# A change to a kernel

A Trainium2 kernel in Tile. Each change is traced through the code before it is run; then its result is given, and at the end why.

## The inputs

From the reference program:

~~~python
D_MODEL = 1024
BATCH = 1
SEQ = 1024
DEPTH = 1
D_MIX = D_MODEL
D_RWKV = D_MIX // 2
D_CONV = D_MIX - D_RWKV
HEAD_DIM = 64
N_RWKV_HEADS = D_RWKV // HEAD_DIM
N_CONV_GROUPS = D_CONV // HEAD_DIM
W_LORA = 32
A_LORA = 32
V_LORA = 32
G_LORA = 96
CONV_WIDTH = 31
FFN_CONV_WIDTH = 3
D_FF = 2816
GLU_COLS = 2 * D_CONV
RWKV_COLS = 3 * D_RWKV + W_LORA + A_LORA + G_LORA
COLS_FIRST = GLU_COLS + RWKV_COLS
COLS_REST = COLS_FIRST + V_LORA
RMS_EPS = 1e-6
LN_EPS = 1e-5
GN_EPS = 64e-5
kernel_name = "rwkv7_conformer_hymba_convffn_trunk"
_drawn_inputs = setup_inputs
def setup_inputs(seed: int = 0) -> dict:
    key = jax.random.key(seed)
    ks = iter(jax.random.split(key, 40))
    f32 = jnp.float32
    def nrm(shape, scale):
        return jax.random.normal(next(ks), shape, f32) * scale
    def unif(shape, lo, hi):
        return jax.random.uniform(next(ks), shape, f32, lo, hi)
    L, Lr = DEPTH, DEPTH - 1
    return {
        "x": nrm((BATCH, SEQ, D_MODEL), 1.0),
        "w_in_first": nrm((D_MODEL, COLS_FIRST), D_MODEL ** -0.5),
        "mu_first": unif((RWKV_COLS,), 0.0, 1.0),
        "w_in_rest": nrm((Lr, D_MODEL, COLS_REST), D_MODEL ** -0.5),
        "mu_rest": unif((Lr, RWKV_COLS + V_LORA), 0.0, 1.0),
        "vres_v0": nrm((Lr, D_RWKV), 0.5),
        "vres_up": nrm((Lr, V_LORA, D_RWKV), 0.1),
        "decay_w0": unif((L, D_RWKV), -6.0, 1.0),
        "decay_up": nrm((L, W_LORA, D_RWKV), 0.1),
        "iclr_a0": nrm((L, D_RWKV), 0.5),
        "iclr_up": nrm((L, A_LORA, D_RWKV), 0.1),
        "gate_up": nrm((L, G_LORA, D_RWKV), G_LORA ** -0.5),
        "k_k": 0.85 + nrm((L, D_RWKV), 0.05),
        "k_a": 1.0 + nrm((L, D_RWKV), 0.05),
        "r_k": nrm((L, N_RWKV_HEADS, HEAD_DIM), 0.1),
        "lnx_g": 1.0 + nrm((L, D_RWKV), 0.05),
        "lnx_b": nrm((L, D_RWKV), 0.01),
        "cconv_w": nrm((L, CONV_WIDTH, D_CONV), CONV_WIDTH ** -0.5),
        "cconv_b": nrm((L, D_CONV), 0.01),
        "cln_g": 1.0 + nrm((L, D_CONV), 0.05),
        "cln_b": nrm((L, D_CONV), 0.01),
        "w_out": nrm((L, D_MIX, D_MODEL), D_MIX ** -0.5),
        "norm_pre_mix": 1.0 + nrm((L, D_MODEL), 0.05),
        "norm_post_mix": 1.0 + nrm((L, D_MODEL), 0.05),
        "norm_pre_ffn": 1.0 + nrm((L, D_MODEL), 0.05),
        "norm_post_ffn": 1.0 + nrm((L, D_MODEL), 0.05),
        "ffn_up": nrm((L, D_MODEL, 2 * D_FF), D_MODEL ** -0.5),
        "ffn_conv_w": nrm((L, FFN_CONV_WIDTH, 2 * D_FF), FFN_CONV_WIDTH ** -0.5),
        "ffn_conv_b": nrm((L, 2 * D_FF), 0.01),
        "ffn_down": nrm((L, D_FF, D_MODEL), D_FF ** -0.5),
    }
def setup_inputs(seed=0):
    import zlib
    import numpy as np
    out = dict(_drawn_inputs(seed))
    spreads = {}
    factors = {'decay_up': 3.732, 'lnx_b': 8.0, 'cconv_b': 4.803, 'cln_b': 8.0, 'ffn_conv_b': 7.022}
    for name, (base, spread) in spreads.items():
        noise = np.random.default_rng([zlib.crc32(name.encode()), seed]).standard_normal(out[name].shape)
        drawn = base * np.exp(spread * noise) if base else spread * noise
        out[name] = __import__('jax').numpy.asarray(drawn.astype(out[name].dtype))
    for name, factor in factors.items():
        out[name] = (out[name] * factor).astype(out[name].dtype)
    return out
~~~

## The kernel

This version passes the check below. Parts that the changes do not touch are left out, as marked.

~~~python
import math
from contextlib import ExitStack, contextmanager
from itertools import cycle
from types import SimpleNamespace
import numpy as np
import concourse.bacc as bacc
import concourse.bass as bass
import concourse.mybir as mybir
import concourse.tile as tile
from concourse.bass_utils import run_bass_kernel_spmd
F32 = mybir.dt.float32
F32R = mybir.dt.float32r
BF16 = mybir.dt.bfloat16
AF = mybir.ActivationFunctionType
ALU = mybir.AluOpType
AX = mybir.AxisListType
PSUM = bass.MemoryType.PSUM
DRAM = bass.MemoryType.DRAM
P = 128
SEQ = 1024
D = 1024
KT = D // P
HALF = 512
QUARTER = 256
CH = 64
NCH = QUARTER // CH
NH = 8
D_RWKV = 512
D_CONV = 512
W_LORA = 32
A_LORA = 32
G_LORA = 96
CONV_W = 31
D_FF = 2816
FT = D_FF // P
HT = FT // 2
GLU = 2 * D_CONV
RMS_EPS = 1e-6
LN_EPS = 1e-5
GN_EPS = 64e-5
HELD = 5
DECAY = math.exp(-0.5)
BUFS = {"v": 2, "gd": 1, "pt": 6, "kk": 1, "l8": 5, "ca": 6, "ck": 6, "r": 2,
        "mixr": 1, "co": 4, "po": 1, "c": 4, "t2": 2}
EARLY, KEPT = 12, 8
JOINT = 10
PLAIN = FT - JOINT
PRIO = {"first": -1000, "top": 100000, "rwkv": 1000, "norm": 200000, "conv": 300000, "proj": 400000}
PARAMS = [
    ("mu_r", 4), ("mu_k", 4), ("mu_v", 4), ("mu_wa", 1), ("mu_g", 1),
    ("k_k", 4), ("k_a", 4), ("r_k", 4), ("lnx_g", 4), ("lnx_b", 4),
    ("w0", 4), ("a0", 4), ("cb", 4), ("cln_g", 4), ("cln_b", 4),
    ("pre_mix", 8), ("pre_ffn", 8), ("cw", 4 * CONV_W),
    ("fw", 3 * 2 * FT), ("fb", 2 * FT),
]
POFF = {}
_o = 0
for _n, _c in PARAMS:
    POFF[_n] = _o
    _o += _c
NPAR = _o
CONSTS = [("ident", 128), ("blk", 128), ("mask", 65), ("scan", 256)]
COFF = {}
_o = 0
for _n, _c in CONSTS:
    COFF[_n] = (_o, _o + _c)
    _o += _c
NCONST = _o
def constants():
    c = np.zeros((P, NCONST), np.float32)
    def put(name, v):
        c[:, COFF[name][0]:COFF[name][1]] = v
    i = np.arange(P)
    put("ident", np.eye(P))
    put("blk", (i[:, None] // 64) == (i[None, :] // 64))
    put("mask", (i[:, None] % CH) <= np.arange(-1, CH)[None, :])
    put("scan", (np.arange(QUARTER) % CH != 0)[None, :])
    return c
class Trunk:
    def __init__(self, ctx, tc, a):
        self.ctx, self.tc, self.nc, self.a = ctx, tc, tc.nc, a
        self.at = dict(PRIO)
        self.n = 0
        self.low_pool = True
    def nm(self, s):
        self.n += 1
        return f"{s}_{self.n}"
    @contextmanager
    def stream(self, name):
        old, self.tc.cur_priority = self.tc.cur_priority, self.at[name]
        yield
        self.at[name], self.tc.cur_priority = self.tc.cur_priority, old
    def bank(self, tag="pb"):
        return self.psum.tile([P, 512], F32, tag=tag, bufs=self.banks[tag], name=self.nm(tag))
    def tl(self, tag, shape, dt=F32):
        return self.mix.tile(shape, dt, tag=tag, bufs=BUFS[tag], name=self.nm(tag))
    def par(self, name, j, n=P):
        c = POFF[name] + j
        return self.params[:n, c:c + 1]
    def con(self, name):
        return self.const[:, COFF[name][0]:COFF[name][1]]
    def mm(self, out, lhsT, rhs, start=True, stop=True, skip=False):
        return self.nc.tensor.matmul(out, lhsT, rhs, start=start, stop=stop, skip_group_check=skip)
    def after(self, i, first):
        self.tc.add_manual_dep(
            i.ins, first.ins.name,
            mybir.DependencyInfo(mybir.DependencyClass.NoSync, mybir.DependencyReason.DATA),
            reason="the bank's first matmul clears it")
    def chain(self, ins):
        for a, b in zip(ins, ins[1:]):
            self.after(b, a)
    def transpose(self, out, in_, n=P):
        self.nc.tensor.transpose(out, in_, self.con("ident")[:n, :n])
    def rstd(self, out, ssum, scale, eps, tag="var"):
        n = out.shape[1]
        v = self.small.tile([P, 8], F32, tag=tag, bufs=2, name=self.nm("var"))
        self.nc.vector.tensor_scalar(v[:, :n], ssum, scale, eps, ALU.mult, ALU.add)
        self.nc.gpsimd.tensor_tensor(out, v[:, :n], self.mhalf[:, :n], ALU.pow)
    def split(self, hi, lo, src, pool=False):
        eng = self.nc.gpsimd if pool else self.nc.vector
        return self.nc.scalar.copy(hi, src), eng.tensor_tensor(lo, src, hi.bitcast(F32), ALU.subtract)
    def weight(self, src, shape, home=None, held=None, kept=None):
        with self.tc.high_priority():
            raw = (self.f2p.tile(shape, F32, tag="f2", name=self.nm("wr")) if held is self.hp else
                   self.wp.tile(shape, F32, tag="wr", bufs=3, name=self.nm("wr")))
            self.load = self.nc.sync.dma_start(raw, src)
            if held:
                hi, lo = self.pair("w", held)
            elif home:
                hi, lo = (home[0].tile(shape, F32R, tag=t, bufs=BUFS[t], name=self.nm("wm")) for t in home[1:])
            else:
                hi, lo = (self.wp.tile(shape, F32R, tag=t, bufs=2, name=self.nm(t)) for t in ("wh", "wl"))
            if kept and kept[0]:
                self.nc.scalar.copy(hi, raw)
                self.nc.sync.dma_start(lo.bitcast(F32), kept[1])
            else:
                self.low = self.split(hi, lo, raw, self.low_pool)[1]
        if kept and not kept[0]:
            self.nc.sync.dma_start(kept[1], lo.bitcast(F32))
        return hi, lo
    def setup(self):
        nc, tc, ctx, a = self.nc, self.tc, self.ctx, self.a
        pool = lambda name, **kw: ctx.enter_context(tc.tile_pool(name=name, bufs=1, **kw))
        self.cp = pool("const")
        self.small = ctx.enter_context(tc.tile_pool(name="small", bufs=4))
        self.wp = ctx.enter_context(tc.tile_pool(name="wp", bufs=1))
        self.hp = ctx.enter_context(tc.tile_pool(name="hp", bufs=2 * KT))
        self.dp = pool("dram", space=DRAM)
        self.rowp = pool("rowp")
        self.psum = pool("psum", space=PSUM)
        cp = self.cp
        self.params = cp.tile([P, NPAR], F32, name="params")
        self.const = cp.tile([P, NCONST], F32, name="const")
        with self.stream("first"):
            nc.sync.dma_start(self.const[:, :P], a["consts"][:, :P])
        nc.sync.dma_start(self.params, a["params"])
        nc.sync.dma_start(self.const[:, P:], a["consts"][:, P:])
        self.mhalf = cp.tile([P, 8], F32, name="mhalf")
        nc.gpsimd.memset(self.mhalf, -0.5)
        self.mixd = self.dp.tile([SEQ, D], F32, name="mixd")
        self.early = self.dp.tile([EARLY, P, HALF], F32, name="early")
        self.x1d = self.dp.tile([SEQ, D], F32, name="x1d")
        self.ssq = cp.tile([P, 8, 4], F32, name="ssq")
        self.lows = self.dp.tile([22, 2, P, 4, P], F32, name="lows")
        self.sums = self.dp.tile([4, HT, P, 512], F32, name="sums")
        self.plain = self.dp.tile([PLAIN, P, HALF], F32, name="plain")
        self.usums = self.dp.tile([4, P, 512], F32, name="usums")
        self.ecarry = cp.tile([P, 2, EARLY, 2], F32, name="ecarry")
    def setup_mixer(self, ctx):
        nc, tc, a = self.nc, self.tc, self.a
        pool = lambda name, bufs=1: ctx.enter_context(tc.tile_pool(name=name, bufs=bufs))
        cp = pool("mconst")
        self.mix = pool("mix")
        self.banks = {"pb": 2, "pc": 1, "pe": 2}
        self.xs = [self.psum.tile([P, 512], F32, name=f"xs{g}") for g in range(2)]
        self.wa = cp.tile([P, HALF], F32, name="wa")
        self.dw = cp.tile([P, 16 + 1024], F32, name="dw")
        nc.gpsimd.memset(self.dw[0:64, 528:1040], 0.0)
        self.Y = self.psum.tile([P, 512], F32, name="Y")
        self.lora = cp.tile([G_LORA, D_RWKV], F32, name="lora")
        nc.sync.dma_start(self.lora, a["lora"][:G_LORA, 2])
        self.lw = cp.tile([96, 2, D_RWKV], F32R, name="lw")
        for e in range(2):
            raw = self.wp.tile([P, D_RWKV], F32, tag="wr", bufs=3, name=self.nm("wr"))
            nc.sync.dma_start(raw, a["lora"][:, e])
            nc.scalar.copy(self.lw[:, e], raw[0:96])
            low = self.lw[64:96, e]
            nc.gpsimd.tensor_tensor(low, raw[64:96], low.bitcast(F32), ALU.subtract)
        self.lx = cp.tile([96, 2, QUARTER], F32R, name="lx")
        n = POFF["k_k"]
        self.omu = cp.tile([P, n], F32, name="omu")
        nc.vector.tensor_scalar(self.omu, self.params[:, :n], -1.0, 1.0, ALU.mult, ALU.add)
        self.hw0 = cp.tile([P, 8], F32, name="hw0")
        nc.vector.tensor_scalar(self.hw0, self.params[:, POFF["w0"]:POFF["w0"] + 8], 0.5, None, ALU.mult)
        self.ka = cp.tile([P, 8], F32, name="ka")
        ka = self.params[:, POFF["k_a"]:POFF["k_a"] + 4]
        nc.vector.tensor_scalar(self.ka[:, 0:4], ka, 0.5, None, ALU.mult)
        nc.vector.tensor_scalar(self.ka[:, 4:8], ka, -0.5, 1.0, ALU.mult, ALU.add)
        cw = self.params[:, POFF["cw"]:POFF["cw"] + 4 * CONV_W]
        nc.vector.tensor_scalar(cw, cw, 0.5, None, ALU.mult)
        self.carry = cp.tile([P, n], F32, name="carry")
        self.ccarry = cp.tile([P, 4, CONV_W - 1], F32, name="ccarry")
    def channels(self, rows, gname, hs, toks, tags=("pn",), diags=None):
        nc = self.nc
        n = len(rows) * P
        per = 512 // n
        for b, k0 in enumerate(range(0, KT, per)):
            ps = self.bank(tags[b % len(tags)])
            for i in range(per):
                k = k0 + i
                for t, row in enumerate(rows):
# ... lines 212 to 222 left out
    def pair(self, what, pool):
        return tuple(pool.tile([P, HALF], F32R, tag="h", name=self.nm(what)) for _ in range(2))
    def pairs(self, what, pool=None):
        return [self.pair(what, pool or self.hp) for _ in range(KT)]
    def load_rows(self, h, rows):
        for t, row in enumerate(rows):
            rs = slice(h * HALF + t * P, h * HALF + (t + 1) * P)
            for j in range(2):
                self.nc.sync.dma_start(row[j], self.a["x"][rs, j * 512:(j + 1) * 512])
    def norm_rows(self, rows):
        nc = self.nc
        for t, row in enumerate(rows):
            ss = self.small.tile([P, 4], F32, tag="ss", name=self.nm("ss"))
            if t % 2:
                bs = self.small.tile([P, 4, 6], F32, tag="gn", bufs=3, name=self.nm("bs"))[:, 0:2]
# ... lines 238 to 250 left out
        ps = self.bank()
# ... lines 252 to 270 left out
    def shift(self, ps, out, mu, h, n=P):
        nc = self.nc
        m = self.params[:n, mu:mu + 1]
        with self.tc.high_priority():
            nc.scalar.activation(out, ps[:n], AF.Copy, scale=self.omu[:n, mu:mu + 1])
            if h == 1:
                nc.vector.scalar_tensor_tensor(
                    out[:, 0:1], self.carry[:n, mu:mu + 1], m, out[:, 0:1], ALU.mult, ALU.add)
            else:
                nc.vector.tensor_copy(self.carry[:n, mu:mu + 1], ps[:n, HALF - 1:HALF])
            nc.vector.scalar_tensor_tensor(
                out[:, 1:], ps[:n, :HALF - 1], m, out[:, 1:], ALU.mult, ALU.add)
    def wa_in(self, h, hs, st):
        nc = self.nc
        ps = self.project(self.a["w_wa"], 64, hs, kept=(h, 21))
        wa = self.wa[0:64]
        self.shift(ps, wa, POFF["mu_wa"], h, 64)
        nc.scalar.activation(wa[:W_LORA], wa[:W_LORA], AF.Tanh)
        st["wa"] = wa
    def gate_in(self, h, hs, st):
        nc = self.nc
        ps = self.project(self.a["w_g"], G_LORA, hs, kept=(h, 20))
        g = self.tl("gd", [G_LORA, HALF])
        self.shift(ps, g, POFF["mu_g"], h, G_LORA)
        nc.scalar.activation(g, g, AF.Tanh, scale=0.5)
        nc.vector.tensor_scalar(g, g, 0.5, 0.5, ALU.mult, ALU.add)
        st["g"] = g
    def rkv_in(self, h, hs, st, name):
        name, pp = name
        j = "rkv".index(name)
        if name == "v":
            t = self.tl("v", [P, 2, HALF])
        else:
            t = self.row("row", 4).rearrange("p (l t) -> p l t", l=2)
        for l in range(2):
            i = 4 * j + 2 * pp + l
            ps = self.project(self.a["w_in"][i], P, hs, h == 0 and name == "k" and pp == l == 0, (h, i))
            self.shift(ps, t[:, l], POFF["mu_r"] + i, h)
        st[name, pp] = t
# ... lines 310 to 329 left out
    def conv(self, st, i):
        nc = self.nc
        c, co, acc = st["c", i], self.tl("co", [P, HALF]), self.bank("pc")
        st["co", i] = co
        w = lambda j: self.par("cw", i * CONV_W + j)
        nc.scalar.activation(acc, c[:, :HALF], AF.Identity, scale=w(0), bias=self.par("cb", i))
        for j in range(1, CONV_W):
            out = co if j == CONV_W - 1 else acc
            nc.vector.scalar_tensor_tensor(out, c[:, j:j + HALF], w(j), acc, ALU.mult, ALU.add)
    def conv_norm(self, st):
        nc = self.nc
        co = [st["co", i] for i in range(4)]
        for t in range(4):
# ... lines 343 to 346 left out
            bs = self.small.tile([P, 6], F32, tag="cs", name=self.nm("bs"))
            nc.vector.bn_stats(bs, ps)
            mv = self.small.tile([P, 4], F32, tag="cs", name=self.nm("mv"))
# ... lines 350 to 359 left out
    def elementwise(self, w):
# ... lines 361 to 367 left out
        w.GE = self.small.tile([P, NCH, NH], F32, tag="GE", bufs=2, name=self.nm("GE"))
# ... lines 369 to 385 left out
        for pp in range(2):
# ... lines 387 to 410 left out
            gd = self.small.tile([P, 2 * NCH], F32, tag="gd", bufs=4, name=self.nm("gd"))
# ... lines 412 to 424 left out
            for l in range(2):
                nc.vector.scalar_tensor_tensor(aa[:, l], r[:, l], self.par("r_k", 2 * pp + l), aa[:, l],
                                               ALU.mult, ALU.mult)
            w.GD.append(gd)
            w.bon.append(aa)
            yield
    def scores(self, w, j):
        nc = self.nc
        AR, BK = w.AR, w.BK
# ... lines 434 to 437 left out
        for c in (2 * j, 2 * j + 1):
            CA = self.tl("ca", [P, NH, CH])
            w.CA.append(CA)
            two = [self.bank("pe") for _ in range(2)]
            part = lambda t, hd, p: t[64 * hd:64 * hd + 64, p, c].rearrange("p a t -> p (a t)")
# ... lines 443 to 449 left out
    def keys(self, w):
# ... lines 451 to 455 left out
        for c in range(NCH):
# ... lines 457 to 459 left out
            CK = self.tl("ck", [P, NH, CH])
            w.CK.append(CK)
            nc.scalar.copy(CK, ps.rearrange("p (h t) -> p h t", h=NH))
        w.RT = RT = self.tl("l8", [P, NCH * NH, CH])
# ... lines 464 to 468 left out
    def bonus(self, w):
        nc = self.nc
        for pp in range(2):
            bo = self.bank("pe")
            b = w.bon[pp]
            self.mm(bo, self.con("blk"), b.rearrange("p l t -> p (l t)"))
            nc.vector.tensor_tensor(b, bo.rearrange("p (l t) -> p l t", l=2),
                                    w.st["v", pp][:, :, w.off:w.off + QUARTER], ALU.mult)
    def inverses(self, w):
# ... lines 478 to 487 left out
        for j in range(1, 15):
            n = 15 - j
            tmp = self.small.tile([P, 56], F32, tag="sub", bufs=1, name=self.nm("sub"))
# ... lines 491 to 494 left out
    def merge(self, w):
# ... lines 496 to 508 left out
        ps = self.bank("pe")
        U = NCH * NH
# ... lines 511 to 535 left out
        heads = lambda t: t.rearrange("p (u t) -> p u t", u=8)
        def second(c, ps, tm, u):
            return self.mm(ps[0:32, u * 32:(u + 1) * 32], tm[:, u], RT[32:64, 8 * c + u, 32:64])
        def done(c, ps):
            us = slice(8 * c, 8 * c + 8)
            nc.scalar.copy(RT[0:32, us, 32:64], heads(ps[0:32, 0:256]))
            if c % 2:
                cs = slice(c - 1, c + 1)
                for hd in range(2):
                    w.merged = nc.scalar.copy(lv[64:128, hd, :, cs], w.AR[64 * hd:64 * hd + 64, :, cs, 0])
        old = None
        for c in range(NCH):
            tm = heads(self.dw[32:64, 256 * (c % 2):256 * (c % 2) + 256])
            ps = self.bank("pe")
            ins = []
            for u in range(8):
                g = 8 * c + u
                ins.append(self.mm(ps[32:64, u * 32:(u + 1) * 32], Lq[64:96, g, 32:64], Lq[64:96, g, 0:32]))
                if old:
                    ins.append(second(*old, u))
            self.chain(ins)
            nc.scalar.copy(tm, heads(ps[32:64, 0:256]))
            if old:
                done(*old[:2])
            old = c, ps, tm
            yield
        for u in range(8):
            second(*old, u)
        done(*old[:2])
    def values(self, w, c):
        R = w.R[c]
        for g in range(2):
            ps = self.xs[g][0:64, 256:512]
            for l in range(2):
                self.transpose(ps[:, l * P:(l + 1) * P],
                               w.st["v", g][:, l, w.off + c * CH:w.off + (c + 1) * CH])
            self.nc.scalar.copy(R[0:64, 4 * g:4 * g + 4], ps.rearrange("p (h t) -> p h t", h=4))
    def recurrence(self, w, c, mixr, last):
# ... lines 574 to 576 left out
        if not last:
# ... lines 578 to 580 left out
            else:
                w.R.append(nxt)
        o = lambda h, b=0: slice(b + (h % 4) * CH, b + (h % 4 + 1) * CH)
        yo = lambda h: slice(h * CH, (h + 1) * CH)
# ... lines 585 to 587 left out
        XG = []
        for g, gs in enumerate(groups):
            x = self.small.tile([P, 4, CH], F32, tag="XG", bufs=2, name=self.nm("XG"))
            nc.scalar.copy(x[0:64], heads(xs[g][64 * g:64 * g + 64, 0:256]))
            if not last:
                nc.gpsimd.tensor_tensor(x[64:128], R[64:128, gs],
                                        w.GE[64:128, c, gs].unsqueeze(2).broadcast_to([64, 4, CH]), ALU.mult)
            XG.append(x)
        ins = []
        for g, gs in enumerate(groups):
            for h in range(4 * g, 4 * g + 4):
                ins.append(self.mm(xs[g][64:128, o(h)], RT[0:64, c * NH + h], XG[g][0:64, h % 4]))
                ins.append(self.mm(Y[:, yo(h)], RT[64:128, c * NH + h], R[64:128, h],
                                   start=h == 0, stop=False, skip=True))
            nc.scalar.copy(R[64:128, gs], heads(xs[g][64:128, 0:256]))
        self.chain(ins)
        for g, gs in enumerate(groups):
            ins = []
            for h in range(4 * g, 4 * g + 4):
                if not last:
                    ins.append(self.mm(xs[g][64:128, o(h, 256)], CK[:, h], R[:, h]))
                ins.append(self.mm(Y[:, yo(h)], CA[:, h], R[:, h], start=False, stop=True, skip=True))
            self.chain(ins)
            if not last:
# ... lines 612 to 615 left out
    def finish(self, w, j, mixr):
# ... lines 617 to 621 left out
        s = self.small.tile([P, 3, 4, 2], F32, tag="gn", name=self.nm("gn"), bufs=3)
# ... lines 623 to 625 left out
        nc.vector.tensor_scalar(s[:, 0], s[:, 0], -1.0 / CH, None, ALU.mult)
        nc.vector.tensor_tensor(y, y, bc(s[:, 0]), ALU.add)
        nc.scalar.activation(y2, y, AF.Square)
        nc.vector.tensor_reduce(s[:, 1], y2, AX.X, ALU.add)
        self.rstd(f8(s[:, 2]), f8(s[:, 1]), 1.0 / CH, GN_EPS, "gv")
        nc.vector.tensor_tensor(y, y, bc(s[:, 2]), ALU.mult)
        ps, gp = self.bank("pe"), self.bank("pe")
        for p in range(4):
            o = slice(p * P, (p + 1) * P)
            self.transpose(ps[:, o], ms[:, p])
        for p in range(4):
            o = slice(p * P, (p + 1) * P)
            self.mm(gp[:, o], self.lora[:, o], w.st["g"][:, ts])
        for p in range(4):
            nc.scalar.activation(ms[:, p], ps[:, p * P:(p + 1) * P], AF.Identity,
                                 bias=self.par("lnx_b", p), scale=self.par("lnx_g", p))
        for pp in range(2):
            two = ms[:, 2 * pp:2 * pp + 2]
            nc.vector.tensor_tensor(two, two, w.bon[pp][:, :, j * P:(j + 1) * P], ALU.add)
        nc.vector.tensor_tensor(ms, ms, gp.rearrange("p (a t) -> p a t", a=4), ALU.mult)
    def w_out(self, h, mixr, co, behind=None):
        nc = self.nc
        if h == 0:
            acts = self.pairs("m")
        else:
            acts = []
            for _ in range(2):
                two = [self.tl("l8", [P, 4, HALF], F32R) for _ in range(2)]
                acts += [tuple(b[:, k] for b in two) for k in range(4)]
        with ExitStack() as gate:
            if behind is not None:
                gate.enter_context(self.tc.issue_after(behind.ins))
            for k in range(KT):
                self.split(*acts[k], mixr[:, k] if k < 4 else co[k - 4])
        def evac(ch, pss, post):
            for b, ps in enumerate(pss):
                o = self.tl("t2", [P, 512])
                with self.tc.high_priority():
                    nc.vector.tensor_tensor(
                        o.rearrange("p (t c) -> p t c", t=2), ps.rearrange("p (t c) -> p t c", t=2),
                        post.unsqueeze(1).broadcast_to([P, 2, 256]), ALU.mult)
                    for t in range(2):
                        tt = 4 * h + 2 * b + t
                        c = slice(t * 256, (t + 1) * 256)
                        nc.scalar.activation(ps[:, c], ps[:, c], AF.Square, accum_out=self.ssq[:, tt, ch:ch + 1])
                r = h * HALF + b * 256
                nc.sync.dma_start(
                    self.mixd[r:r + 256, ch * 256:(ch + 1) * 256].rearrange("(t p) c -> p t c", t=2),
                    o.rearrange("p (t c) -> p t c", t=2))
        for ch in range(4):
            post = self.tl("po", [P, 256])
            nc.sync.dma_start(post, self.a["post_mix"][:, ch * 256:(ch + 1) * 256].broadcast_to([P, 256]))
            pss = self.xs if ch == 1 else [self.bank("pe" if h and ch == 2 else "pb") for _ in range(2)]
            for k2 in range(KT // 2):
                wh, wl = self.weight(self.a["w_out"][ch, k2], [P, 2, 256], (self.mix, "ca", "ck") if h else None)
                for t in range(4):
                    for kk in range(2):
                        k = 2 * k2 + kk
                        hi, lo = acts[k]
                        s = slice(t * P, (t + 1) * P)
                        out = pss[t // 2][:, (t % 2) * 256:(t % 2 + 1) * 256]
                        start = k == 0 and t % 2 == 0
                        i = self.mm(out, hi[:, s], wh[:, kk], start=start, stop=False, skip=True)
                        if start:
                            first = i
                        elif k == 0 and kk == 0:
                            self.after(i, first)
                        self.mm(out, hi[:, s], wl[:, kk], start=False, stop=False, skip=True)
                        self.mm(out, lo[:, s], wh[:, kk], start=False, stop=k == KT - 1, skip=True)
            evac(ch, pss, post)
    def setup_ffn(self, ctx):
        nc, tc = self.nc, self.tc
        pool = lambda name, bufs=1: ctx.enter_context(tc.tile_pool(name=name, bufs=bufs))
        cp = pool("fconst")
        self.turn = cycle([lambda: self.xs[0], lambda: self.xs[1]]
                          + [lambda t=t: Trunk.bank(self, t) for t in ("pe", "pe", "pb", "pb")])
        self.bank = lambda tag="pb": self.Y if tag == "pn2" else Trunk.bank(self, "pc") if tag == "pn" else next(self.turn)()
        self.nrowp = pool("nrowp")
        self.ap = pool("actp", 2 * (FT - KT) - KEPT)
        self.h1p = pool("h1p", 2 * KT)
        self.tp = pool("tp", 8)
        self.f2p = pool("f2p", 6)
        self.post_ffn = cp.tile([P, D], F32, name="post_ffn")
        nc.sync.dma_start(self.post_ffn, self.a["post_ffn"].broadcast_to([P, D]))
        self.fcarry = cp.tile([P, 2, FT, 2], F32, name="fcarry")
        self.fss = cp.tile([P, 8, 2], F32, name="fss")
    def row(self, tag, n):
        return (self.rowp if tag == "row" else self.nrowp).tile([P, D], F32, tag=tag, bufs=n, name=self.nm(tag))
    def norm_ffn(self, h, row, piece, hs, ahead=2, tags=("pn",), dg=None, pool=None):
        nc = self.nc
        rows, diags = [], []
        cut = lambda c: slice(c * 512, (c + 1) * 512)
        def channels(tp):
            if not tp:
                hs.extend(self.pairs("f", pool))
            ts = slice(2 * tp, 2 * tp + 2)
            self.channels(rows[ts], "pre_ffn", hs, slice(tp * 256, (tp + 1) * 256), tags, diags[ts] or None)
        r = self.small.tile([P, 8], F32, tag="nr", bufs=1, name=self.nm("nr"))
        sf = self.small.tile([P, 4, 4], F32, tag="sf", bufs=1, name=self.nm("sf"))
        nc.vector.tensor_reduce(r[:, 0:4], self.ssq[:, 4 * h:4 * h + 4], AX.X, ALU.add)
        self.rstd(r[:, 4:8], r[:, 0:4], 1.0 / D, RMS_EPS)
        for t in range(4):
            if t == ahead:
                channels(0)
            tt = 4 * h + t
            rs = slice(tt * P, (tt + 1) * P)
            x, s = row(), sf[:, t]
            nc.sync.dma_start(x, self.a["x"][rs])
            for c in range(2):
                m = piece()
                nc.sync.dma_start(m, self.mixd[rs, cut(c)])
                nc.vector.scalar_tensor_tensor(x[:, cut(c)], m, r[:, 4 + t:5 + t], x[:, cut(c)], ALU.mult, ALU.add)
                nc.scalar.activation(m, x[:, cut(c)], AF.Square, accum_out=s[:, c:c + 1])
            nc.sync.dma_start(self.x1d[rs], x)
            nc.vector.tensor_tensor(s[:, 2:3], s[:, 0:1], s[:, 1:2], ALU.add)
            self.rstd(s[:, 3:4], s[:, 2:3], 1.0 / D, RMS_EPS)
            if dg is None:
                nc.scalar.activation(x, x, AF.Copy, scale=s[:, 3:4])
            else:
                nc.vector.tensor_scalar(dg[:, t], self.con("ident"), s[:, 3:4], None, ALU.mult)
                diags.append(dg[:, t])
            rows.append((x[:, :512], x[:, 512:]))
            yield
        channels(1)
    def taps(self, h, i, br, ps, acc):
        nc = self.nc
        ch = br * FT + i
        carry = (self.ecarry if i < EARLY else self.fcarry)[:, br, i]
        w = lambda j: self.par("fw", j * 2 * FT + ch)
        with self.tc.high_priority():
            nc.scalar.activation(acc, ps, AF.Identity, scale=w(2), bias=self.par("fb", ch))
            if h == 0:
                nc.scalar.copy(carry, ps[:, HALF - 2:])
            else:
                for c, k, j in ((0, 1, 1), (0, 0, 0), (1, 1, 0)):
                    a = acc[:, c:c + 1]
                    nc.scalar.activation(a, carry[:, k:k + 1], AF.Identity, scale=w(j), bias=a)
            for j in (1, 0):
                o = 2 - j
                nc.vector.scalar_tensor_tensor(acc[:, o:], ps[:, :HALF - o], w(j), acc[:, o:], ALU.mult, ALU.add)
    def ffn_pair(self, h, hs, i, temp, out=None):
        nc = self.nc
        accs = []
        for br in range(2):
            ps = self.project(self.a["ffn_up"][br * FT + i], P, hs)
            accs.append(temp())
            self.taps(h, i, br, ps, accs[br])
        nc.scalar.activation(accs[0], accs[0], AF.Gelu_apprx_tanh)
        out = accs[0] if out is None else out
        self.gated = nc.vector.tensor_tensor(out, accs[0], accs[1], ALU.mult)
        return out
    def beside(self, *parts):
        with ExitStack() as gate:
            for mark in (self.gated, self.low, self.load):
                gate.enter_context(self.tc.issue_after(mark.ins))
            for p in parts:
                next(p, None)
    def four(self, ps, w, hs, start, stop):
        wh, wl = w
        for k, (hi, lo) in enumerate(hs):
            self.mm(ps, wh[:, k], hi, start=start and k == 0, stop=False, skip=True)
            self.mm(ps, wh[:, k], lo, start=False, stop=False, skip=True)
            self.mm(ps, wl[:, k], hi, start=False, stop=stop and k == 3, skip=True)
    def gates(self, hs, acts, firsts, side):
        nc = self.nc
        old = None
        def second(i, ps, act):
            self.four(ps, self.weight(self.a["ffn_up"][i, 1], [P, 4, P]), hs[4:], False, True)
            self.taps(0, i, 0, ps, act)
            self.gated = nc.scalar.activation(act, act, AF.Gelu_apprx_tanh)
        for n, i in enumerate(range(PLAIN, FT)):
            ps = self.bank()
            self.four(ps, self.weight(self.a["ffn_up"][i, 0], [P, 4, P]), hs[:4], True, True)
            with self.tc.high_priority():
                nc.vector.tensor_copy(firsts[n], ps)
            if old:
                second(*old)
                side()
            old = i, ps, acts[n]
        second(*old)
        side()
    def act_sums(self, h0, h1, S):
        nc = self.nc
        f = lambda t: t.bitcast(F32)
        add = lambda o, x, y: nc.vector.tensor_tensor(o, x, y, ALU.add)
        sub = lambda o, x, y: nc.vector.tensor_tensor(o, x, y, ALU.subtract)
        def pair(n, hi, lo, src):
            self.split(hi, lo, src)
            S[n].append((hi, lo))
        for k in range(4):
            a11, a12, a21, a22 = h0[k], h0[4 + k], h1[k], h1[4 + k]
            two = [p.tile([P, D], F32R, tag=t, bufs=4, name=self.nm("s")) for p, t in ((self.nrowp, "nrow"), (self.rowp, "row"))]
            x, y, z = (self.f2p.tile([P, HALF], F32, tag="f2", name=self.nm("r")) for _ in range(3))
            whole = lambda out, a: add(out, f(a[0]), f(a[1]))
            whole(z, a11)
            whole(x, a21)
            sub(z, z, x)
            pair(3, *a11, z)
            whole(y, a22)
            add(x, x, y)
            pair(1, two[0][:, :512], two[0][:, 512:], x)
            yield
            sub(y, y, z)
            pair(2, two[1][:, :512], two[1][:, 512:], y)
            whole(z, a12)
            sub(z, z, y)
            pair(4, *a12, z)
            yield
    def shared(self, i, S, A22, act0, act1, raws):
        nc = self.nc
        temp = lambda: self.f2p.tile([P, HALF], F32, tag="f2", name=self.nm("acc"))
        kview = lambda t: t.rearrange("p (k m) -> p k m", k=4)
        up = self.a["ffn_up"]
        def add(out, x, y):
            with self.tc.high_priority():
                nc.vector.tensor_tensor(out, x, y, ALU.add)
        if raws is None:
            T = lambda n: self.weight(kview(self.usums[n - 1]), [P, 4, P])
            b22 = lambda: self.weight(up[FT + i, 1], [P, 4, P])
        else:
            with self.tc.high_priority():
                b11, b12, b21, b22r = raws
                for n in (1, 3, 0, 2):
                    self.load = nc.sync.dma_start(kview(raws[n]), up[n % 2 * FT + i, n // 2])
                t3 = self.wp.tile([P, HALF], F32, tag="wr", bufs=3, name=self.nm("t3"))
                self.four_sums(b11, b12, b21, b22r, t3)
            def pair(raw):
                with self.tc.high_priority():
                    hi, lo = (self.wp.tile([P, HALF], F32R, tag=t, bufs=2, name=self.nm(t)) for t in ("wh", "wl"))
                    self.low = self.split(hi, lo, raw, True)[1]
                return kview(hi), kview(lo)
            T = lambda n: pair((b12, b11, t3, b21)[n - 1])
            b22 = lambda: pair(b22r)
        x, y, z = (self.bank() for _ in range(3))
        self.four(x, T(2), S[2], True, True)
        add(act1, act1, x)
        self.four(y, T(1), S[1], True, True)
        W = temp()
        add(W, act1, y)
        self.four(z, T(3), S[3], True, True)
        add(x, W, z)
        self.four(y, b22(), S[4], False, True)
        add(y, act1, y)
        self.four(z, T(4), A22, False, True)
        add(z, act1, z)
        two = [temp() for _ in range(2)]
        self.taps(0, i, 1, y, two[0])
        nc.vector.tensor_tensor(act0, act0, two[0], ALU.mult)
        self.taps(1, i, 0, z, act1)
        nc.scalar.activation(act1, act1, AF.Gelu_apprx_tanh)
        self.taps(1, i, 1, x, two[1])
        nc.vector.tensor_tensor(act1, act1, two[1], ALU.mult)
    def four_sums(self, b11, b12, b21, b22, t3):
        sub = lambda o, x, y, op=ALU.subtract: self.nc.gpsimd.tensor_tensor(o, x, y, op)
        sub(t3, b22, b12)
        sub(b12, b12, b11)
        sub(b11, t3, b11, ALU.add)
        sub(b21, b21, b11)
    def weight_sums(self):
        nc, a = self.nc, self.a
        work = [(lambda r, c, j=j: a["ffn_down"][c, r * HT + j], lambda n, j=j: self.sums[n - 1, j]) for j in range(HT)]
        work.insert(2, (lambda r, c: a["ffn_up"][c * FT + PLAIN, r].rearrange("p k m -> p (k m)"),
                        lambda n: self.usums[n - 1]))
        for src, dst in work:
            b = [self.tp.tile([P, 512], F32, tag="tp", name=self.nm("b")) for _ in range(4)]
            for n in range(4):
                nc.sync.dma_start(b[n], src(n // 2, n % 2))
            self.four_sums(*b, b[3])
            for n, t in ((3, 3), (1, 1), (2, 0), (4, 2)):
                nc.sync.dma_start(dst(n), b[t])
            yield
    def ffn_out(self, tt, f):
        nc = self.nc
        rs = slice(tt * P, (tt + 1) * P)
        cut = lambda c: slice(c * 512, (c + 1) * 512)
        xs = [self.f2p.tile([P, 512], F32, tag="f2", name=self.nm("x")) for _ in range(2)]
        for c, x in enumerate(xs):
            nc.sync.dma_start(x, self.x1d[rs, cut(c)])
        s = self.small.tile([P, 2], F32, tag="ss", name=self.nm("ss"))
        nc.vector.tensor_tensor(s[:, 0:1], self.fss[:, tt, 0:1], self.fss[:, tt, 1:2], ALU.add)
        self.rstd(s[:, 1:2], s[:, 0:1], 1.0 / D, RMS_EPS)
        for c, x in enumerate(xs):
            nc.vector.scalar_tensor_tensor(x, f[c], s[:, 1:2], x, ALU.mult, ALU.add)
            nc.sync.dma_start(self.a["out"][rs, cut(c)], x)
    def ffn_down(self, acts):
        nc = self.nc
        first = self.tc.high_priority
        self.low_pool = False
        A11, A12, A21, A22 = acts[0][:HT], acts[0][HT:], acts[1][:HT], acts[1][HT:]
        B = lambda r, c: lambda j: self.a["ffn_down"][c, r * HT + j]
        T = lambda n: lambda j: self.sums[n - 1, j]
        X = [self.bank() for _ in range(4)]
        Y = [self.bank(t) for t in ("pb", "pb", "pn", "pn2")]
        halves = lambda: [row[:, c * 512:(c + 1) * 512] for row in (self.row("nrow", 4) for _ in range(2)) for c in range(2)]
        four = lambda: [self.tp.tile([P, 512], F32, tag="tp", name=self.nm("c")) for _ in range(4)]
        def tt(out, a, b, op=ALU.add):
            nc.vector.tensor_tensor(out, a, b, op)
            return out
        def s3(j):
            return tt(self.f2p.tile([P, HALF], F32, tag="f2", name=self.nm("s3")), A11[j], A21[j], ALU.subtract)
        def product(banks, src, wt, start, after, then=lambda j: None, held=(), soon=True):
            ops, n = [], HT - len(held)
            for j in range(HT):
                with first():
                    hi, lo = self.pair("a", self.h1p)
                    self.split(hi, lo, src(j))
                    then(j)
                wh, wl = self.weight(wt(j), [P, 512], held=self.h1p if j % 2 else None) if j < n else held[j - n]
                op = (hi, wh), (hi, wl), (lo, wh)
                if j >= n:
                    ops.append(op)
                else:
                    for t in range(4):
                        mms(banks[t], t, op, start and j == 0, j == HT - 1)
            ins = []
            for t in range(4):
                for i, op in enumerate(ops):
                    ins += mms(banks[t], t, op, False, i == len(held) - 1)
                with first() if soon else ExitStack():
                    after(t)
            self.chain(ins)
        def mms(ps, t, op, start, stop):
            return [self.mm(ps, a[:, t * P:(t + 1) * P], w, start=start and i == 0, stop=stop and i == 2, skip=True)
                    for i, (a, w) in enumerate(op)]
        def norm(h, t, c, f, src, junk):
            nc.scalar.activation(junk, src, AF.Square, accum_out=self.fss[:, 4 * h + t, c:c + 1])
            tt(f, src, self.post_ffn[:, c * 512:(c + 1) * 512], ALU.mult)
        s1, s7 = halves(), halves()
        product(X, lambda j: A11[j], B(0, 0), True, lambda t: nc.scalar.copy(s1[t], X[t]))
        product(Y, s3, T(3), True, lambda t: nc.scalar.copy(s7[t], Y[t]))
        c11 = four()
        product(X, lambda j: A12[j], B(1, 0), False, lambda t: norm(
            0, t, 0, c11[t], X[t], self.f2p.tile([P, 512], F32, tag="f2", name=self.nm("junk"))))
        c21 = four()
        late = []
        def hold(j, every=2):
            if j % every == 1 and len(late) < HELD:
                late.append(self.weight(B(1, 1)(HT - HELD + len(late)), [P, 512], held=self.hp))
        def after4(j):
            tt(A22[j], A21[j], A22[j])
        def after5(j):
            hold(j, 3)
            tt(A11[j], A22[j], A11[j], ALU.subtract)
        def after6(j):
            hold(j)
            tt(A12[j], A12[j], A11[j], ALU.subtract)
        product(Y, lambda j: A22[j], T(4), False, lambda t: tt(c21[t], s1[t], Y[t]), after4)
        product(X, lambda j: A22[j], T(1), True, lambda t: tt(s7[t], s7[t], X[t]), after5)
        def second(t):
            tt(c21[t], c21[t], Y[t])
            tt(s1[t], s1[t], Y[t])
            norm(1, t, 0, c21[t], c21[t], Y[t])
            tt(s7[t], s7[t], s1[t])
            norm(1, t, 1, s7[t], s7[t], Y[t])
            self.ffn_out(4 + t, (c21[t], s7[t]))
        def last(t):
            tt(s1[t], s1[t], X[t])
            norm(0, t, 1, s1[t], s1[t], X[t])
            self.ffn_out(t, (c11[t], s1[t]))
        product(Y, lambda j: A11[j], T(2), True, second, after6, soon=False)
        product(X, lambda j: A12[j], B(1, 1), False, last, held=late)
    def run(self):
# ... lines 988 to 993 left out
        with ExitStack() as ctx:
            self.setup_ffn(ctx)
            h1 = []
            norm = self.norm_ffn(1, lambda: self.row("nrow", 4),
                                 lambda: self.f2p.tile([P, HALF], F32, tag="f2", name=self.nm("m")), h1, 3,
                                 ("pn", "pn2"), pool=self.h1p)
            sums = self.weight_sums()
            temp = lambda: self.f2p.tile([P, HALF], F32, tag="f2", name=self.nm("acc"))
            act = lambda: self.ap.tile([P, HALF], F32, tag="act", name=self.nm("act"))
            for i, e in enumerate(early[:KEPT]):
                nc.sync.dma_start(self.early[i], e)
            one = [self.ffn_pair(0, h0, i, temp, act()) for i in range(EARLY, PLAIN)]
            both = [[act() for _ in range(JOINT)] for _ in range(2)]
            turn = cycle((True, False))
            self.gates(h0, *both, lambda: self.beside(*[norm] if len(h1) == 0 else [norm, sums] if next(turn) else []))
            list(norm)
            S = [[] for _ in range(5)]
# ... lines 1011 to 1016 left out
            raws = [self.h1p.tile([P, HALF], F32, tag="h", name=self.nm("b")) for _ in range(8)]
            for n, i in enumerate(range(PLAIN, FT)):
                self.shared(i, S, h1[4:], both[0][n], both[1][n], raws[n % 2 * 4:n % 2 * 4 + 4] if n else None)
            kept = []
            for i in range(0, KEPT, 2):
                two = self.row("row", 4)
                nc.sync.dma_start(two.rearrange("p (i t) -> p i t", i=2), self.early[i:i + 2].rearrange("i p t -> p i t"))
                kept += [two[:, :HALF], two[:, HALF:]]
            back = [self.hp.tile([P, HALF], F32, tag="h", name=self.nm("act")) for _ in range(2 * KT)]
            for i in range(KEPT, EARLY):
                nc.sync.dma_start(back[PLAIN + i - KEPT], self.early[i])
            for i in range(PLAIN):
                nc.sync.dma_start(back[i], self.plain[i])
            acts = [kept + back[PLAIN:] + one + both[0], back[:PLAIN] + both[1]]
            self.ffn_down(acts)
    def mixer(self, sts):
        nc, tc = self.nc, self.tc
        W = [None] * 4
        mixes = [None] * 2
        def project(h, hs, names):
            with self.stream("proj"):
                for n in names.split():
                    if n == "w":
                        self.wa_in(h, hs, sts[h])
                    elif n == "g":
                        self.gate_in(h, hs, sts[h])
                    elif n[0] == "u":
                        self.glu_in(h, hs, sts[h], int(n[1]))
                    else:
                        self.rkv_in(h, hs, sts[h], (n[0], int(n[1])))
        def weave(*parts):
            with self.stream("rwkv"):
                parts = list(parts)
                while parts:
                    parts = [p for p in parts if next(p, parts) is None]
        def quarter(q):
            W[q] = SimpleNamespace(off=(q % 2) * QUARTER, st=sts[q // 2], GD=[], bon=[], R=[], CA=[], CK=[])
            return self.elementwise(W[q])
        def chunk(q, c):
            with self.stream("rwkv"):
                if c == 0:
                    W[q].R.append(self.R)
                self.values(W[q], c)
                self.recurrence(W[q], c, mixes[q // 2], q == 3 and c == NCH - 1)
        def step(fn, q, *args):
            if q < 4:
                with self.stream("rwkv"):
                    fn(W[q], *args)
# ... lines 1065 to 1091 left out
        def conv(h, i, behind=None):
            with ExitStack() as gate, self.stream("conv"):
                if behind is not None:
                    gate.enter_context(tc.issue_after(behind.ins))
                self.conv(sts[h], i)
        def conv_norm(h):
            with self.stream("conv"):
                self.conv_norm(sts[h])
        def channels(rows, hs):
            with self.stream("norm"):
                self.channels(rows, "pre_mix", hs, slice(0, HALF), ("pe", "pb", "pb"))
# ... lines 1103 to 1158 left out
        with self.stream("proj"):
            piece = lambda: self.tl("pt", [P, HALF])
            for i in range(EARLY):
                if i >= KEPT:
                    early.append(self.early[i])
                    nc.sync.dma_start(early[-1], self.ffn_pair(0, h0, i, piece))
                    continue
                if i % 2 == 0:
                    two = self.row("row", 4)
                early.append(self.ffn_pair(0, h0, i, piece, two[:, i % 2 * HALF:(i % 2 + 1) * HALF]))
        prepare(4)
        with self.stream("proj"):
# ... lines 1171 to 1177 left out
    def kmajor(cols):
        m = cols.shape[1]
        return np.ascontiguousarray(cols.reshape(2, 4, P, m).transpose(0, 2, 1, 3))
# ... lines 1181 to 1192 left out
    def rows(m, nk):
        return np.ascontiguousarray(m.reshape(nk, P, 2, 512).transpose(2, 0, 1, 3))
# ... lines 1195 to 1200 left out
    def pad(v):
        r = np.zeros(P, np.float32)
        r[:v.size] = v
        return r
# ... lines 1205 to 1221 left out
def build(nc, arrays):
    a = {n: nc.dram_tensor(n, v.shape, F32, kind="ExternalInput").ap() for n, v in arrays.items()}
    a["out"] = nc.dram_tensor("out", (SEQ, D), F32, kind="ExternalOutput").ap()
    with tile.TileContext(nc, schedule_with_timeline_sim=True) as tc, ExitStack() as ctx:
        Trunk(ctx, tc, a).run()
def kernel(**inputs):
    arrays = pack(inputs)
    nc = bacc.Bacc("TRN2", target_bir_lowering=False, num_devices=1)
    build(nc, arrays)
    res = run_bass_kernel_spmd(nc, [arrays], core_ids=[0])
    return np.asarray(res.results[0]["out"]).reshape(np.shape(inputs["x"]))
~~~

## The check

Each version is built for the chip and then run in the instruction-level simulator with its race detector on. The run must end, and the outputs must be finite and agree with the reference within bounds. A version can fail by a data race, a semaphore race, a deadlock, NaN or inf, wrong values, a read of memory that it has not written, or a refusal by the build. The simulator fills memory that was never written with NaN and refuses most reads of bytes that still belong to an earlier tile. Tile gives a tile its slot at its first write; tiles of one tag take their slots in the order in which the code first writes them, while other ready work may be reordered; a deadlock over slots is found when the kernel is built.

## Change 1, to the kernel above

~~~diff
--- before.py
+++ after.py
@@ -42,8 +42,8 @@
 DECAY = math.exp(-0.5)
 BUFS = {"v": 2, "gd": 1, "pt": 6, "kk": 1, "l8": 5, "ca": 6, "ck": 6, "r": 2,
         "mixr": 1, "co": 4, "po": 1, "c": 4, "t2": 2}
-EARLY, KEPT = 12, 8
-JOINT = 10
+EARLY, KEPT = 11, 8
+JOINT = 11
 PLAIN = FT - JOINT
 PRIO = {"first": -1000, "top": 100000, "rwkv": 1000, "norm": 200000, "conv": 300000, "proj": 400000}
 PARAMS = [
@@ -788,7 +788,7 @@
             self.mm(ps, wl[:, k], hi, start=False, stop=stop and k == 3, skip=True)
     def gates(self, hs, acts, firsts, side):
         nc = self.nc
-        old = None
+        old = []
         def second(i, ps, act):
             self.four(ps, self.weight(self.a["ffn_up"][i, 1], [P, 4, P]), hs[4:], False, True)
             self.taps(0, i, 0, ps, act)
@@ -798,12 +798,13 @@
             self.four(ps, self.weight(self.a["ffn_up"][i, 0], [P, 4, P]), hs[:4], True, True)
             with self.tc.high_priority():
                 nc.vector.tensor_copy(firsts[n], ps)
-            if old:
-                second(*old)
+            old.append((i, ps, acts[n]))
+            if n >= 3:
+                second(*old.pop(0))
                 side()
-            old = i, ps, acts[n]
-        second(*old)
-        side()
+        for o in old:
+            second(*o)
+            side()
     def act_sums(self, h0, h1, S):
         nc = self.nc
         f = lambda t: t.bitcast(F32)
~~~

### Trace

1. The diff, hunk by hunk.
- Hunk 1: `EARLY` 12 → 11, `JOINT` 10 → 11, so `PLAIN = FT - JOINT` goes 12 → 11. Touches DRAM `early`, `plain`, SBUF `ecarry`, the tiles of tag "act" in `both`, the 16 `back` tiles, the slices in `acts`, and the loop bounds of `gates` and `shared`.
- Hunk 2: `old = None` → `old = []` in `gates`.
- Hunk 3: `second` now trails by three gates instead of one, and a tail loop runs the remaining three with `side()`. Touches the rotating PSUM banks from `self.turn`, weight tags "wr", "wh", "wl", the first-write order of "act", and when `side()` is called.

2. Index checks for the new constants. `self.early` has 11 planes and the mixer loop `for i in range(EARLY)` sends i = 8, 9, 10 there; i = 0..7 go into four "row" tiles. `one = [... for i in range(EARLY, PLAIN)]` was range(12, 12) and is range(11, 11), empty both times. `carry = (self.ecarry if i < EARLY else self.fcarry)[:, br, i]`: i = 11 now uses `fcarry`, whose size is FT = 22; in h = 0 it is written by `taps(0, ...)` in `gates` and `shared`, and read by `taps(1, ...)` in `shared`. `weight_sums` forms `usums` from `c * FT + PLAIN`, and `shared` uses it only at n = 0, i = PLAIN. These agree.

3. `gates` by hand, 11 trips, i = 11..21. n = 0, 1, 2: a half group and a copy to `firsts[n]`. n = 3: the same, then `second` of n = 0. n = 10: `firsts[10]`, then `second` of n = 7. Tail: n = 8, 9, 10. Does every gate get its second half? Pops 0..7 are 8 entries, and the tail has 3: 11 in all, closed by `for o in old:`.

4. PSUM in `gates`. Are four open accumulations too many? `self.turn` cycles xs0, xs1, pe, pe, pb, pb: six banks. When n is opened, n-3, n-2 and n-1 are still open, four in total. Each group has a bank to itself, so a group's `start=True` clears no other group's bits; the Trainium skill page on PSUM states that clearing covers only the bank holding the output. The second half has start False and adds to bits that are set. The copy to `firsts[n]` reads a finished half sum, ordered against TensorE by Tile. The longer trail is sound in itself.

5. `side()` runs 8 + 3 = 11 times against 9 + 1 = 10 before. The generators are advanced with `next(p, None)`, so an extra call is harmless, and `list(norm)` drains the rest. The marks `self.gated`, `self.low` and `self.load` exist by the first call, since a `second` precedes it.

6. Do the "act" tiles still fit? The pool is `self.ap = pool("actp", 2 * (FT - KT) - KEPT)` = 2 * 14 - 8 = 20 slots, and this line is not in the diff. The tiles come from `both = [[act() for _ in range(JOINT)] for _ in range(2)]`: 2 * 10 = 20 before, 2 * 11 = 22 now. `one` adds none. Two tiles are without a slot unless some tile is released early enough.

7. First writes in order: firsts0..2, then (firsts3, act0), (firsts4, act1), ... (firsts10, act7). That is 11 + 8 = 19 tiles. The tail writes act8, the 20th, then act9, the 21st, by `nc.scalar.activation(acc, ps, AF.Identity, ...)` in `taps`, and act10, the 22nd.

8. Which of the first 20 can be released before act9 is written? `firsts` is `both[1]`, and `acts[1] = back[:PLAIN] + both[1]`, so A22 = `acts[1][11:]` = `both[1][0..10]`. A22 is read and rewritten in `ffn_down`. act0..act8 are `both[0][0..8]`; the length of `acts[0]` has to be counted to see who reads them last.

9. `acts[0] = kept + back[PLAIN:] + one + both[0]`. `kept` has 8 entries. `back` has 2 * KT = 16, so `back[11:]` has 5. `both[0]` has 11. Total 24, where the old code had 8 + 4 + 0 + 10 = 22. A11 = entries 0..10 = kept plus back[11..13]. A12 starts at entry 11: back[14], back[15], then both[0][0..8] for j = 2..10. So act0..act8 are all read by `product(X, lambda j: A12[j], ...)` and by `after6` in `ffn_down`. None of the 20 tiles holding slots is released before `ffn_down`.

10. Can `ffn_down` progress without act9? Since entries 22 and 23 of `acts[0]` are not read, act9 and act10 are not inputs of it, so the cycle has to be looked for through other resources. `product` with A22 needs both[1][10], finished in `shared` n = 10. Gate 9's bank cannot be evacuated until act9 has a slot, as its reader is that activation. Gate n holds rotation index n mod 6: gate 9 is the second "pe", gate 10 (index 4) is a "pb". One "pe" and one "pb" therefore stay occupied.

11. `shared` takes `x, y, z = (self.bank() for _ in range(3))`. The bank draws advance by three per call, so over successive calls the triples cover both "pe" and both "pb". Whatever the phase (lines 1011-1016 are left out and may draw banks), a call draws either two "pe" or two "pb" together, since three consecutive indices out of the order xs0, xs1, pe, pe, pb, pb and the complementary three cannot all avoid a same-tag pair. For instance (pe, pe, pb): x is read last by `self.taps(1, i, 1, x, two[1])`, after y was written and read, while y has no slot until x is released. With a slot of each tag gone, it stops.

12. Also `shared` at n = 9 itself does `nc.vector.tensor_tensor(act0, act0, two[0], ALU.mult)` on act9, so its `two[0]` of tag "f2" cannot be released either. Hence the chain: act9 waits for a slot, the slot waits for `ffn_down`, `ffn_down` waits for `shared`, `shared` waits for banks held by the gate that would write act9. It does not depend on timing.

13. The second consequence of step 9: who writes back[14]? Stores go to `back[PLAIN + i - KEPT]` = 11, 12, 13 and to `back[i]` for i < 11. back[14] and back[15] are never loaded. The second product splits A12[0] = back[14], read before any write; its later write is in `after6`. Gates would also be paired with wrong rows of `ffn_down`, as act0 stands at j = 2 of A12. Both faults would show up only if the schedule could be completed, unless tracing itself objects to the unwritten tile, which no printed line settles.

14. Forecast. The certain, earliest fault is the slot shortage: 22 "act" tiles for 20 slots, all holders living into `ffn_down`. A deadlock over slots is found at the build, ahead of any simulated read of back[14]. The remaining doubt is whether the unwritten tile is reported first. A deadlock is forecast.

Verdict before the run: it deadlocks (chance of passing: 2 in 100).

### Result

The version deadlocked.

~~~text
DeadlockException: Deadlock detected!
Tile act_1773_11306 (needed by I-11311, InstDMACopy from kernel.py::1028) is waiting for a slot of tag 'h' of pool 'hp' (bufs=16); all of that tag's slots are held by f_868_5973, f_869_5974, f_870_5975, f_871_5976, f_872_5977, f_873_5978, f_874_5979, f_875_5980, f_876_5981, f_877_5982, f_878_5983, f_879_5984, f_880_5985, f_881_5986, f_882_5987, f_883_5988.
Tile act_1208_8074 (needed by I-8730, InstActivation from kernel.py::756) is waiting for a slot of tag 'act' of pool 'actp' (bufs=20); all of that tag's slots are held by act_1199_8065, act_1200_8066, act_1201_8067, act_1202_8068, act_1203_8069, act_1204_8070, act_1205_8071, act_1206_8072, act_1207_8073, act_1210_8076, act_1211_8077, act_1212_8078, act_1213_8079, act_1214_8080, act_1215_8081, act_1216_8082, act_1217_8083, act_1218_8084, act_1219_8085, act_1220_8086.
Tile row_1758_11287 (needed by I-11288, InstDMACopy from kernel.py::1024) is waiting for a slot of tag 'row' of pool 'rowp' (bufs=4); all of that tag's slots are held by s_1369_8881, s_1413_9115, s_1456_9348, s_1500_9582.
Tile pe_1742_11177 (needed by I-11184, InstMatmult from kernel.py::103) is waiting for a slot of tag 'pe' of pool 'psum' (bufs=2); all of that tag's slots are held by pe_1314_8571, pe_1727_11060.
Tile wh_1752_11232 (needed by I-11234, InstTensorCopy from kernel.py::121) is waiting for a slot of tag 'wh' of pool 'wp' (bufs=2); all of that tag's slots are held by wh_1745_11180, wh_1750_11215.
Tile pb_1744_11179 (needed by I-11219, InstMatmult from kernel.py::103) is waiting for a slot of tag 'pb' of pool 'psum' (bufs=2); all of that tag's slots are held by pb_1325_8630, pb_1743_11178.
Tile wr_1804_11404 (needed by I-11405, InstDMACopy from kernel.py::126) is waiting for a slot of tag 'wr' of pool 'wp' (bufs=3); all of that tag's slots are held by wr_1789_11338, wr_1794_11360, wr_1799_11382.
[cut]
~~~

## Trying a fix

Steps 6 to 12 found it: `act_1208_8074` is `both[0][9]`; 1199 to 1207 and 1210 to 1220 hold all 20 slots. The pool needs `2 * JOINT` slots. Step 13's slip remains: `back` must have `PLAIN + EARLY - KEPT` tiles, 14. The message is cut.

~~~diff
--- before.py
+++ after.py
@@ -702,5 +702,5 @@
         self.bank = lambda tag="pb": self.Y if tag == "pn2" else Trunk.bank(self, "pc") if tag == "pn" else next(self.turn)()
         self.nrowp = pool("nrowp")
-        self.ap = pool("actp", 2 * (FT - KT) - KEPT)
+        self.ap = pool("actp", 2 * JOINT)
         self.h1p = pool("h1p", 2 * KT)
         self.tp = pool("tp", 8)
@@ -1024,5 +1024,5 @@
                 nc.sync.dma_start(two.rearrange("p (i t) -> p i t", i=2), self.early[i:i + 2].rearrange("i p t -> p i t"))
                 kept += [two[:, :HALF], two[:, HALF:]]
-            back = [self.hp.tile([P, HALF], F32, tag="h", name=self.nm("act")) for _ in range(2 * KT)]
+            back = [self.hp.tile([P, HALF], F32, tag="h", name=self.nm("act")) for _ in range(PLAIN + EARLY - KEPT)]
             for i in range(KEPT, EARLY):
                 nc.sync.dma_start(back[PLAIN + i - KEPT], self.early[i])
~~~

With 22 slots every gate evacuates its bank, so `shared` gets its triples. With 14 tiles in `back`, `acts[0]` has 8 + 3 + 0 + 11 = 22 entries, all written, and each gate meets its own rows. The five held weight pairs need ten "h" slots; `A21` frees eleven. The new cost is 4 KiB per partition; the printed pools leave room for it. Left-out loops that count on 12 plain pairs are the remaining risk. Chance of passing: 85 in 100.

The patched version passed the check.

The run confirms that 22 "act" slots fit and that the build, outputs and race detector accept the patched version; it was not run on a chip. The slot hunk cures the deadlock for the check. The `back` hunk follows from the printed index count, but no run tested it alone. The whole change is kept, at 4 KiB more per partition. The space forecast leaned on printed pools only; the build bears it out.

## Why change 1 failed

A tile gets its slot at its first write, and a cycle of waits over slots stops the build; the rule comes from the section on the check and from the message. Before the change, `2 * (FT - KT) - KEPT` and `2 * JOINT` were both 20, and `EARLY - KEPT + PLAIN` was 16, equal to `2 * KT`. These lines agreed by value and not by expression, so changing the constants parted them.

On a chip. The build stops while the instructions are being ordered, so no program exists and nothing reaches a chip.

The trace in hindsight. The forecast was right. Steps 6 to 9 decided it.

Step 11 is false in "a call draws either two "pe" or two "pb" together". A triple (xs0, xs1, pe) draws neither pair. The names fit that triple at n = 9 and (pe, pb, pb) at n = 10, not the example "(pe, pe, pb)". The step claimed this for every phase, and the real phase is set partly by left-out lines. It also omitted the `fcarry` column that gate 9's `taps` writes and `self.taps(1, i, 0, z, act1)` reads. The message has `pe_1727`, whose name fits z at n = 9, still held; by elimination in the printed code its last readers wait for that column, though the message does not say so.

Step 13 is false in "The second product splits A12[0]": it is the third product. Its unwritten back[14] is real in the printed code, though the build stopped before anything could read it. The patched version has no such tile. The first result settles that the slot deadlock is reported first.

To carry over. When a constant sets how many tiles of one tag live together, recount them against the pool's `bufs`, even where that is written with other constants. Then trace whether any holder can be released before the first tile left without a slot is written. Recount also the lists that are sliced by the same constant.
